# A change to a kernel

A Trainium2 kernel in Tile. Each change is traced through the code before it is run; then its result is given, and at the end why.

## The inputs

From the reference program:

~~~python
D_MODEL = 1024
BATCH = 1
SEQ = 1024
DEPTH = 1
CHUNK = 64
D_PLE = 256
N_MIXERS = 4
D_GROUP = D_MODEL // N_MIXERS
D_MIX = N_MIXERS * D_GROUP
HEAD_DIM = 64
N_GROUP_HEADS = D_GROUP // HEAD_DIM
GMLP_BLOCK = 128
DN_CONV = 4
RW_DECAY_LORA = 64
RW_AAA_LORA = 64
RW_GATE_LORA = 128
RW_LNX_EPS = 64e-5
CONF_CONV = 31
D_FF = 256 * round(8 * D_MODEL / (3 * 256))
FFN_CONV = 3
NORM_EPS = 1e-6
LN_EPS = 1e-5
A_COLS = 2 * D_GROUP
B_COLS = 4 * D_GROUP + 2 * N_GROUP_HEADS
C_COLS = 3 * D_GROUP + RW_DECAY_LORA + RW_AAA_LORA + RW_GATE_LORA
D_COLS = 2 * D_GROUP
D_IN = A_COLS + B_COLS + C_COLS + D_COLS
_first_inputs = first_inputs
_narrow_inputs = first_inputs
MEM_LEN = 256
D_MIX_2 = D_MODEL
SSD_WIDTH = D_MIX_2 // 2
SSD_HEAD_DIM = 64
SSD_HEADS = SSD_WIDTH // SSD_HEAD_DIM
SSD_GROUPS = 2
SSD_HEADS_PER_GROUP = SSD_HEADS // SSD_GROUPS
SSD_STATE = 128
SSD_CONV = 4
SSD_CHUNK = 128
SSD_XBC = SSD_WIDTH + 2 * SSD_GROUPS * SSD_STATE
S5_WIDTH = D_MIX_2 // 4
def setup_inputs(seed=0):
    out = dict(first_inputs(seed))
    for name, value in second_inputs(seed + 1).items():
        if name != "x":
            out[name + "_2"] = value
    return out
def setup_inputs(seed=0):
    import zlib
    import numpy as np
    out = dict(_drawn_inputs(seed))
    spreads = {}
    factors = {}
    for name, (base, spread) in spreads.items():
        noise = np.random.default_rng([zlib.crc32(name.encode()), seed]).standard_normal(out[name].shape)
        drawn = base * np.exp(spread * noise) if base else spread * noise
        out[name] = jnp.asarray(drawn.astype(out[name].dtype))
    for name, factor in factors.items():
        out[name] = (out[name] * factor).astype(out[name].dtype)
    return out
~~~

## The kernel

This version passes the check below. Parts that the changes do not touch are left out, as marked.

~~~python
import math
from contextlib import ExitStack
import numpy as np
import concourse.bass as bass
import concourse.tile as tile
from concourse import mybir
from concourse._compat import with_exitstack
DT = mybir.dt
F32 = DT.float32
F32R = DT.float32r
I32 = DT.int32
AF = mybir.ActivationFunctionType
ALU = mybir.AluOpType
AX = mybir.AxisListType
PSUM = bass.MemoryType.PSUM
DRAM = bass.MemoryType.DRAM
P = 128
T = 1024
D = 1024
KD = D // P
HALF = 512
Q = 256
NQ = T // Q
DFF = 2816
NF = DFF // P
ALPHA = 2.0 ** 0.25
# ... lines 27 to 34 stand in the diff
    ("lnx_g", 2), ("lnx_b", 2), ("dn_cw", 24), ("dn_o_g", 1), ("cf_cw", 62),
    ("cf_b", 2), ("cf_g", 2), ("cf_lb", 2), ("ffn_cw", 66), ("bs", 4),
    ("sd_cw", 32), ("sd_cb", 8), ("sd_nw", 4), ("s5_gb", 2), ("rg_cw", 8), ("rg_cb", 2), ("rg_ba", 2),
    ("rg_bx", 2), ("rg_lam", 2), ("ln1_g", 8), ("ln1_b", 8), ("ln2_g", 8), ("ln2_b", 8),
# ... lines 39 to 67 left out
class Emit:
    def __init__(self, ctx, tc, a, out, dbg=None):
        self.ctx, self.tc, self.nc = ctx, tc, tc.nc
        self.a, self.out = a, out
        self.dbg = dbg or {}
        self.n = 0
        self.turn = {}
# ... lines 75 to 82 stand in the diff
        return self.t(self.psp, [P, HALF], f"bank{banks[n % len(banks)]}")
    def early(self, off=200000):
        return self.tc.high_priority(off)
    def setup(self):
        nc, tc, ctx = self.nc, self.tc, self.ctx
        cp = self.cp = ctx.enter_context(tc.tile_pool(name="const", bufs=1))
        self.psp = ctx.enter_context(tc.tile_pool(name="psum", bufs=1, space=PSUM))
        self.dram = ctx.enter_context(tc.tile_pool(name="scratch", bufs=1, space=DRAM))
        self.col_t = self.t(cp, [P, NCOL], "cols")
        with self.early(300000):
# ... lines 93 to 96 left out
        self.sp = ctx.enter_context(tc.tile_pool(name="small", bufs=2))
    def k(self, name, n=None):
        if name == "ident":
            name, n = "ident4", P
        o = KOFF[name]
        return self.cst[:, o:o + (n or dict(CST)[name])]
    def col(self, name, i):
        o = COFF[name] + i
        return self.col_t[:, o:o + 1]
    def colr(self, name):
        o = COFF[name]
        return self.col_t[:, o:o + dict(COLS)[name]]
# ... lines 109 to 121 stand in the diff
            nc.vector.tensor_sub(lo[:, :n], raw[:, :n], hi[:, :n].bitcast(F32))
        return hi[:, :n], lo[:, :n]
    def mm3(self, ps, wh, wl, xh, xl, first, last, swap=False):
        mm = self.nc.tensor.matmul
        if not swap:
            mm(ps, lhsT=wh, rhs=xh, start=first, stop=False)
            mm(ps, lhsT=wh, rhs=xl, start=False, stop=False)
            mm(ps, lhsT=wl, rhs=xh, start=False, stop=last)
        else:
            mm(ps, lhsT=xh, rhs=wh, start=first, stop=False)
            mm(ps, lhsT=xh, rhs=wl, start=False, stop=False)
            mm(ps, lhsT=xl, rhs=wh, start=False, stop=last)
    def split(self, hi, lo, x):
        self.nc.scalar.copy(hi, x)
        self.nc.vector.tensor_sub(lo, x, hi.bitcast(F32))
    def rsqrt(self, v, n, pool=None, tag="rs"):
        nc = self.nc
        sp = pool or self.sp
# ... lines 140 to 144 left out
        for _ in range(3):
# ... lines 146 to 150 left out
        ps = self.psum(kind)
# ... lines 152 to 156 left out
        ps = self.psum(kind)
# ... lines 158 to 162 left out
    def expneg(self, x, n, sp, tag, pw=3, th=None, e=None):
# ... lines 164 to 166 left out
        nc.scalar.activation(th, x, AF.Tanh, scale=0.5 / 2 ** pw)
# ... lines 168 to 172 left out
        for _ in range(pw):
# ... lines 174 to 213 left out
        ps = self.bcast_tok(r, 4)
# ... lines 215 to 222 left out
    def rms_next(self, hf, acc, g, ks=range(KD)):
# ... lines 224 to 227 left out
    def gemm(self, unit, act, sink, kd=KD):
        wh, wl = unit
        wh = wh.rearrange("p (k n) -> p k n", k=kd)
        wl = wl.rearrange("p (k n) -> p k n", k=kd)
        for hf in range(2):
# ... lines 233 to 237 left out
    def phase1(self, mc):
        nc, tc = self.nc, self.tc
        with ExitStack() as st:
            hp = st.enter_context(tc.tile_pool(name="hn", bufs=1, reuse_waits="tile"))
            self.open_rstd(hp)
            act = [(self.t(hp, [P, KD, HALF], f"hi{h}", F32R), self.t(hp, [P, KD, HALF], f"lo{h}", F32R)) for h in range(2)]
            with tc.tile_pool(name="xin", bufs=1) as xp, tc.tile_pool(name="xt", bufs=2) as xt:
                one = self.t(xp, [P, 1], "one")
                nc.vector.memset(one, 1.0)
                un, xs = [], []
# ... lines 248 to 269 left out
            zp = st.enter_context(tc.tile_pool(name="zp", bufs=2, reuse_waits="tile"))
            cfp = st.enter_context(tc.tile_pool(name="cfp", bufs=1, reuse_waits="tile"))
            self.rwkv_setup(mc)
            h2 = self.proj_d(un, act, cfp, zp)
            with tc.tile_pool(name="gm", bufs=1, reuse_waits="tile") as gm:
# ... lines 275 to 299 left out
    def proj_a(self, act, cfp, zp):
# ... lines 301 to 304 left out
        for m, (dst, nw) in enumerate(((u2, 264), (v2, 256))):
            un = [self.wload(self.a["w_u" if m == 0 else "w_v"][kk], 4 * nw) for kk in range(2)]
            un = [(h.rearrange("p (k n) -> p k n", k=4), l.rearrange("p (k n) -> p k n", k=4)) for h, l in un]
            for tt in range(8):
                hf, o = tt // 4, (tt % 4) * P
                ps = self.psum("mm")
                for k in range(KD):
                    wh, wl = un[k // 4]
# ... lines 313 to 327 left out
        nc.scalar.activation(s, s, AF.Tanh, scale=math.sqrt(2.0 / math.pi))
        nc.vector.scalar_tensor_tensor(out, s, 1.0, x, op0=ALU.add, op1=ALU.mult)
    def gmlp(self, u2, v2, cfp, zp):
# ... lines 331 to 346 left out
        for q in range(4):
            sl = v2[:, 2 * q:2 * q + 2]
            nc.vector.tensor_mul(sl, sl, vgb[:, 0].unsqueeze(1).to_broadcast([P, 2, Q]))
            nc.vector.tensor_add(sl, sl, vgb[:, 1].unsqueeze(1).to_broadcast([P, 2, Q]))
        for h in range(4):
            ps = self.psum("s")
            pv = ps.rearrange("p (n d) -> p n d", n=8)
# ... lines 354 to 360 left out
                    nc.tensor.transpose(ps[:, i * P:(i + 1) * P], u2[:, hf * 4 + i, j * P:(j + 1) * P], self.k("ident"))
# ... lines 362 to 407 left out
    def conformer(self, h2, cfp, zp):
# ... lines 409 to 415 left out
        for hf in range(2):
            sl = slice(hf * HALF, (hf + 1) * HALF)
# ... lines 418 to 439 left out
    def derive(self):
        nc, cp = self.nc, self.cp
        def aff(name, mul, add):
            src = self.colr(name)
# ... lines 444 to 470 left out
    def inverse(self, nts, ip, n):
# ... lines 472 to 493 left out
        for dst, src, sc in ((x, xl, scr[0]), (xt, xlt, scr[1])):
# ... lines 495 to 517 left out
        ps = self.psum("inv")[:, :Q].rearrange("p (h n) -> p h n", h=8)
# ... lines 519 to 523 left out
        ps = self.psum("inv")[:, :Q].rearrange("p (h n) -> p h n", h=8)
# ... lines 525 to 531 left out
        for c in range(2):
# ... lines 533 to 537 left out
            nc.scalar.copy(y[64:128], ps[64:128, :Q].rearrange("p (h n) -> p h n", h=4))
            ps = self.psum("inv")
# ... lines 540 to 557 left out
    def rwkv_a(self, c, rp, lp):
        nc = self.nc
        V, A, G, PE = nc.vector, nc.scalar, nc.gpsimd, nc.tensor
        ident = self.k("ident")
        pm = self.t(rp, [P, 8, P], "rwpm", bufs=2)
        nc.sync.dma_start(pm, self.zc[:, :, c * P:(c + 1) * P].rearrange("k p t -> p k t"))
        r, k, v = pm[:, 0:2], pm[:, 2:4], pm[:, 4:6]
# ... lines 565 to 571 stand in the diff
        thw = tmp()
        for j in range(2):
            A.activation(thw[:, j], ps[:, 0, j], AF.Tanh, scale=0.5, bias=self.hw0[:, j:j + 1])
        ps = bank()
# ... lines 576 to 580 left out
        for j in range(2):
            A.activation(tha[:, j], ps[:, 0, j], AF.Tanh, scale=0.5, bias=self.ha0[:, j:j + 1])
        gate = self.t(lp, [P, 2, P], "rwgate")
        A.copy(gate, ps[:, 1])
# ... lines 585 to 587 left out
        A.activation(q, u, AF.Copy, scale=_cosh[3], bias=_cosh[2])
        V.tensor_mul(q, q, u)
        V.scalar_tensor_tensor(q, q, _cosh[1], u, op0=ALU.add, op1=ALU.mult)
        s = tmp()
        A.activation(s, u, AF.Copy, scale=_sinh[2], bias=_sinh[1])
        V.tensor_mul(s, s, u)
        V.scalar_tensor_tensor(s, s, _sinh[0], thw, op0=ALU.add, op1=ALU.mult)
        w = tmp()
        V.scalar_tensor_tensor(w, q, _cosh[0], s, op0=ALU.add, op1=ALU.subtract)
        wi = tmp()
        V.scalar_tensor_tensor(wi, q, _cosh[0], s, op0=ALU.add, op1=ALU.add)
# ... lines 599 to 609 left out
        kp = tmp()
# ... lines 611 to 615 left out
        ar = self.t(lp, [P, 2, 2, P], "rwar")
        V.tensor_mul(ar[:, :, 0], kkr, E[:, :, 0:P])
        V.tensor_mul(ar[:, :, 1], r, E[:, :, 1:P + 1])
        kh = self.t(rp, [P, 2, P], "rwkh")
        V.tensor_mul(kh, kp, Ei)
        bh = self.t(rp, [P, 2, P], "rwbh")
        V.scalar_tensor_tensor(bh, tha, 1.0, kkr, op0=ALU.add, op1=ALU.mult)
# ... lines 623 to 626 left out
        V.tensor_mul(rk, r, kp)
        ps = bank()
# ... lines 629 to 634 left out
        V.reciprocal(d2, d2)
        V.tensor_mul(bh, bh, d2)
        bv = self.t(lp, [P, 2, P], "rwbv")
        V.tensor_mul(bv, ps[:, 0], v)
        ps = bank()
        for j in range(2):
            PE.transpose(ps[:, 0, j], v[:, j], ident)
        for j in range(2):
            PE.matmul(ps[:, 1, j], lhsT=kh[:, j], rhs=dg[:, j], start=True, stop=True)
        vk = self.t(lp, [P, 2, 2, P], "rwvk")
        A.copy(vk, ps)
        bhT = self.t(lp, [P, 2, P], "rwbhT")
        ps = bank()
        for j in range(2):
            PE.matmul(ps[:, 0, j], lhsT=bh[:, j], rhs=dg[:, j], start=True, stop=True)
        A.copy(bhT, ps[:, 0])
        mp = self.cst[:, KOFF["strT"]:KOFF["strT"] + 2 * P].rearrange("p (a n) -> p a n", a=2)
        m4 = self.t(lp, [P, 4, 2, 2, P], "rwm4")
# ... lines 653 to 659 stand in the diff
            for n, cs in ((P, slice(64, P)), (64, slice(0, 64))):
                V.tensor_mul(m4[0:n, h, :, :, cs], ps[0:n, :, :, cs], mp[0:n, :, cs].unsqueeze(1).to_broadcast([n, 2, 2, 64]))
        return gate, ec, ar, bv, bhT, vk, m4
    def rwkv_c(self, parts, xt, yp, yy):
        nc = self.nc
        V, A, PE = nc.vector, nc.scalar, nc.tensor
        gate, ec, ar, bv, bhT, vk, m4 = parts
# ... lines 667 to 670 left out
        def read(a, w, x):
            ps = self.psum("cr")
            for j in range(2):
                PE.matmul(ps[:, j * P:(j + 1) * P], lhsT=ar[:, j, a], rhs=self.S[:, j], start=True, stop=False)
                for h in (2 * j, 2 * j + 1):
                    hs = slice(h * 64, (h + 1) * 64)
# ... lines 677 to 680 left out
        A.copy(r0, read(0, [m4[:, :, 0, 0]], [vT]))
        ps = self.psum("cr")
# ... lines 683 to 694 left out
    def dn_setup(self, keep, pool):
        nc = self.nc
        V, A = nc.vector, nc.scalar
        def sc(tag, n=32):
            return self.t(pool, [P, n], tag)
        def kp(tag, n=32):
            return self.t(keep, [P, n], tag)
        al = sc("dnal")
# ... lines 703 to 712 left out
        V.tensor_scalar(be, be, 0.5, 0.5, op0=ALU.mult, op1=ALU.add)
        ps = self.psum("ad")
# ... lines 715 to 736 left out
    def deltanet_a(self, c, rp, lp):
        nc = self.nc
        V, A, PE = nc.vector, nc.scalar, nc.tensor
        ident = self.k("ident")
# ... lines 741 to 750 left out
        ps = self.psum("ad")
# ... lines 752 to 768 left out
        ps = self.psum("ad")
# ... lines 770 to 777 left out
        at, nt = (self.t(lp, [P, 4, P], z) for z in ("dnat", "dnnt"))
        ps = self.psum("ad")
# ... lines 780 to 795 left out
    def deltanet_c(self, c, parts, xt, yp, ot):
        nc = self.nc
        V, A, PE = nc.vector, nc.scalar, nc.tensor
        kq, gt, d2b, oq, khT, vb, at, _ = parts
# ... lines 800 to 803 left out
        ps = self.psum("cd")
# ... lines 805 to 810 left out
        ps = self.psum("cd")
# ... lines 812 to 814 left out
        vh = self.t(yp, [P, Q], "dnvh")
        V.tensor_mul(h4(vh), h4(ps[:, :Q]), bc(d2b))
        ps = self.psum("cd")
# ... lines 818 to 833 left out
    def heads_out(self, c, ra, da, y8, yp):
        nc = self.nc
        V, A, PE = nc.vector, nc.scalar, nc.tensor
# ... lines 837 to 845 left out
        V.tensor_reduce(va, sq, axis=AX.X, op=ALU.add)
# ... lines 847 to 852 left out
        V.tensor_tensor(y8, y8, rs.unsqueeze(2).to_broadcast([P, 8, 64]), op=ALU.mult)
        ps = self.psum("ho").rearrange("p (j t) -> p j t", j=4)
        yf = y8.rearrange("p (j e) d -> p j (e d)", e=2)
        for j in range(4):
            PE.transpose(ps[:, j], yf[:, j], self.k("ident"))
        yo = self.t(yp, [P, 4, P], "yo")
        for j in range(2):
            A.activation(yo[:, 2 + j], ps[:, j], AF.Identity, scale=self.col("lnx_g", j), bias=self.col("lnx_b", j))
# ... lines 861 to 863 left out
        nc.sync.dma_start(self.od[2:6, :, c * P:(c + 1) * P].rearrange("k p t -> p k t"), yo)
    def mixers1(self):
        tc = self.tc
        with ExitStack() as st:
# ... lines 868 to 877 stand in the diff
                y8 = self.t(yp, [P, 8, 64], "y8", bufs=2)
                self.rwkv_c(ra, xt, yp, y8[:, 0:4])
                self.deltanet_c(c, da, xt, yp, y8[:, 4:8])
                with self.early(500):
                    self.heads_out(c, ra, da, y8, yp)
            for c in range(T // P):
                lp = lps[c % len(lps)]
                ra = self.rwkv_a(c, rp, lp)
                with self.early(2000):
                    da = self.deltanet_a(c, rp, lp)
                with self.early(200):
                    xt = self.inverse((ra[6][:, :, 1, 0], da[7]), ip, c)
# ... lines 890 to 902 stand in the diff
        if not isinstance(group, tuple):
            group = (group,) * -(-len(srcs) // group)
        ends = np.cumsum(group)
        for g, e in zip(ends - group, ends):
            un = [(n, srcs[n] if isinstance(srcs[n], tuple) else self.wload(srcs[n], kd * P)) for n in range(g, min(e, len(srcs)))]
            un = [(n, h.rearrange("p (k n) -> p k n", k=kd), l.rearrange("p (k n) -> p k n", k=kd)) for n, (h, l) in un]
            for hf in range(2):
                for n, wh, wl in un:
                    ps = self.psum(kind)
                    for k in range(kd):
                        self.mm3(ps, wh[:, k], wl[:, k], act[hf][0][:, k], act[hf][1][:, k], k == 0, k == kd - 1)
                    with self.early(100000):
                        sink(n, hf, ps)
    def gemm_lag(self, srcs, act, sink, lag, extra):
        un = {}
        N = srcs.shape[0]
        for i in range(N + lag):
            for n, hf in ((i, 0), (i - lag, 1)):
                if not 0 <= n < N:
                    continue
                if hf == 0:
                    o = n % (3 + extra) < 3
                    un[n] = [v.rearrange("p (k n) -> p k n", k=KD) for v in self.wload(srcs[n], KD * P, None if o else self.x4)]
                wh, wl = un[n]
                ps = self.psum("l1" if hf else "mm")
                for k in range(KD):
                    self.mm3(ps, wh[:, k], wl[:, k], act[hf][0][:, k], act[hf][1][:, k], k == 0, k == KD - 1)
                with self.early(100000):
                    sink(n, hf, ps)
    def open_mid(self):
        self.wp = self.ctx.enter_context(self.tc.tile_pool(name="wts", bufs=3, reuse_waits="tile"))
        hp = self.ctx.enter_context(self.tc.tile_pool(name="mid", bufs=1, reuse_waits="tile"))
# ... lines 935 to 939 left out
    def wout1(self):
        nc, tc = self.nc, self.tc
        with tc.tile_pool(name="wo", bufs=4, side="right", reuse_waits="tile") as wp:
# ... lines 943 to 956 left out
    def ffn(self, fp):
        nc = self.nc
        V, A = nc.vector, nc.scalar
        blocks = [(0, 2)] + [(f, 4) for f in range(2, NF, 4)]
        sx = ExitStack()
        sp = sx.enter_context(self.tc.tile_pool(name="s5m", bufs=1, side="right", reuse_waits="tile"))
        for fi, (ft, nf) in enumerate(blocks):
# ... lines 964 to 969 left out
            if last:
                sx.close()
                np_ = sx.enter_context(self.tc.tile_pool(name="nacc", bufs=1, side="right", reuse_waits="tile"))
# ... lines 973 to 1028 left out
    def ple(self, fp):
        nc = self.nc
        V, A = nc.vector, nc.scalar
        ph = self.t(fp, [P, 2, T], "phi", F32R, bufs=1)
        pl = self.t(fp, [P, 2, T], "plo", F32R, bufs=1)
        for k in range(2):
            for hf in range(2):
                sl = slice(hf * HALF, (hf + 1) * HALF)
                x = self.t(fp, [P, HALF], "t2k", bufs=4)
                nc.sync.dma_start(x, self.a["pT"][k, :, sl])
                self.split(ph[:, k, sl], pl[:, k, sl], x)
        acc = self.accs(fp)
        wp = [None, None]
        def sink(n, hf, ps):
            if n % 4 == 0 and hf == 0:
                w = self.wload(self.a["w_pp"][n // 4], 1024)
                wp[n // 4] = [v.rearrange("p (k n) -> p k n", k=2) for v in w]
            wh, wl = wp[n // 4]
# ... lines 1047 to 1049 left out
            sl = slice(hf * HALF, (hf + 1) * HALF)
            ns = slice(n % 4 * P, (n % 4 + 1) * P)
            ps2 = self.psum("s")
            for k in range(2):
                self.mm3(ps2, wh[:, k, ns], wl[:, k, ns], ph[:, k, sl], pl[:, k, sl], k == 0, k == 1)
# ... lines 1055 to 1058 left out
                self.rms_next(hf, acc[hf], "fin_g")
                for k in range(KD):
                    x = self.h[hf][:, k]
                    V.scalar_tensor_tensor(x, x, self.col("fin_g", k), self.rb[hf], op0=ALU.mult, op1=ALU.mult)
# ... lines 1063 to 1095 stand in the diff
        act = self.act
        for hf in range(2):
            nc.sync.dma_start(self.hd[hf], self.h[hf])
# ... lines 1099 to 1105 left out
        def pool(st, name, bufs):
            return st.enter_context(tc.tile_pool(name=name, bufs=bufs, side="right", reuse_waits="tile"))
        zs = ExitStack()
        zp = pool(zs, "z2", 2)
        with ExitStack() as st:
            s5 = pool(st, "s5", 1)
            rg = pool(st, "rg", 1)
# ... lines 1113 to 1118 left out
            self.s5(s5)
# ... lines 1120 to 1132 left out
            def zgemm(m, nw):
                un = [self.wload(self.a["w_z0" if m == 0 else "w_z1"][kk], 4 * nw) for kk in range(2)]
                un = [(h.rearrange("p (k n) -> p k n", k=4), l.rearrange("p (k n) -> p k n", k=4)) for h, l in un]
                for tt in range(8):
                    hf, o = tt // 4, (tt % 4) * P
                    ps = self.psum("mm")
                    for k in range(KD):
                        wh, wl = un[k // 4]
# ... lines 1141 to 1153 left out
            with tc.tile_pool(name="sdt", bufs=1, side="right", reuse_waits="tile") as tp:
# ... lines 1155 to 1175 left out
        with ExitStack() as st:
            sd = pool(st, "sd", 2)
            zgemm(1, 256)
            for j in range(2):
                for hf in range(2):
                    y = self.t(sd, [P, HALF], "sdxe")
                    nc.sync.dma_start(y.rearrange("p (s k) -> p s k", s=8), self.y5[j, :, :, hf * 64:(hf + 1) * 64])
                    hi, lo = (v[:, 4 + j].rearrange("p (k s) -> p s k", s=8) for v in act[hf])
# ... lines 1184 to 1189 left out
        hf = sl.start // HALF
        s = slice(sl.start - hf * HALF, sl.stop - hf * HALF)
        self.split(self.act[hf][0][:, k, s], self.act[hf][1][:, k, s], x)
    def rglru(self, xr, gr, big, rg):
        nc = self.nc
        V, A, PE, G = nc.vector, nc.scalar, nc.tensor, nc.gpsimd
# ... lines 1196 to 1202 left out
        sp = self.softplus(self.nlam, 2, self.sp, "rgsp")
# ... lines 1204 to 1208 left out
        for j in range(2):
# ... lines 1210 to 1213 left out
            for hf in range(2):
                sl = slice(hf * HALF, (hf + 1) * HALF)
# ... lines 1216 to 1238 left out
            for hf in range(2):
                sl = slice(hf * HALF, (hf + 1) * HALF)
# ... lines 1241 to 1243 left out
    def s5_setup(self, sp):
        nc = self.nc
        V, A, PE, G = nc.vector, nc.scalar, nc.tensor, nc.gpsimd
        NG = 16
# ... lines 1248 to 1251 left out
        def sm(tag):
# ... lines 1253 to 1302 left out
        A.activation(t, t, AF.Tanh, scale=0.5)
# ... lines 1304 to 1309 left out
        V.tensor_scalar(big, big, 0.25, None, op0=ALU.is_gt)
# ... lines 1311 to 1343 left out
        un = self.t(sp, [P, 2, NG], "s5un")
        b8 = sm("s5b8")
        V.tensor_scalar(b8, b, 8.0, None, op0=ALU.mult)
        sn, cs, _ = sincos(b8)
# ... lines 1348 to 1350 left out
        V.tensor_scalar(a8, a, 8.0, None, op0=ALU.mult)
# ... lines 1352 to 1371 left out
        ds = self.t(sp, [P, NG], "s5ds")
# ... lines 1373 to 1382 left out
    def s5_matrices(self, sp, g0, n, small):
        nc = self.nc
        V, A, PE, G = nc.vector, nc.scalar, nc.tensor, nc.gpsimd
        pw, un, bb, cx, ds = small
# ... lines 1387 to 1403 left out
        for g in range(g0, g0 + n):
            big = self.t(sp, [P, 9, 16], "s5big")
            for z in range(2):
# ... lines 1407 to 1416 left out
                x1, x2 = (cx[:, 0, g], cx[:, 1, g]) if z == 0 else (cx[:, 1, g], cx[:, 0, g])
# ... lines 1418 to 1428 left out
                    V.scalar_tensor_tensor(tl[:, P:P + 16], self.k("ident")[0:16, 0:16], ds[0:16, g:g + 1], tl[:, P:P + 16],
                                           op0=ALU.mult, op1=ALU.add)
# ... lines 1431 to 1434 left out
    def s5(self, sp):
        nc = self.nc
        V, A, PE, G = nc.vector, nc.scalar, nc.tensor, nc.gpsimd
# ... lines 1438 to 1467 left out
        y5 = self.t(sp, [P, 2, 8, P], "s5ug")
# ... lines 1469 to 1472 left out
        for hf in range(2):
# ... lines 1474 to 1490 left out
        V, A, PE, G = nc.vector, nc.scalar, nc.tensor, nc.gpsimd
# ... lines 1492 to 1499 left out
        ps = self.psum("rg")
# ... lines 1501 to 1508 left out
    def ssd(self, sp):
        nc = self.nc
        V, A, PE, G = nc.vector, nc.scalar, nc.tensor, nc.gpsimd
        ident = self.k("ident")
        dt, w0, e = self.sd_dt, self.sd_w0, self.sd_e
        eA, cd, ds = (e[:, o:o + 64].rearrange("p (c h) -> p c h", c=8) for o in (0, 64, 128))
# ... lines 1515 to 1521 left out
        for c in range(8):
# ... lines 1523 to 1581 left out
            for i in range(4):
                hi, lo = (v[:, i, o:o + P] for v in self.act[hf])
# ... lines 1584 to 1586 left out
    def x4(self, z, shape=(P, T)):
        return self.t(self.lp, shape, f"x4{z}", F32R, bufs=4)
    def x2(self, shape=(P, HALF), dt=F32):
        return self.t(self.lp, shape, "x2", dt, bufs=7)
    def y2(self, z, shape=(P, HALF)):
        return self.t(self.xs, shape, f"y2{z}", bufs=3)
    def ln_sink(self, g, b):
        nc = self.nc
        V, A, PE = nc.vector, nc.scalar, nc.tensor
        acc = {}
        def sink(n, hf, ps):
            new = self.x2 if hf else lambda: self.y2(1)
            if n == 0:
                acc[hf] = [self.x2() if hf else self.y2(0) for _ in range(3)]
            sh, s1, s2 = acc[hf]
            x = self.h[hf][:, n]
            r = new()
            nc.sync.dma_start(r, self.hd[hf, :, n])
            V.scalar_tensor_tensor(x, r, ALPHA, ps, op0=ALU.mult, op1=ALU.add)
            if n == 0:
                pm = self.psum("s")
                PE.matmul(pm, lhsT=self.k("ones"), rhs=x, start=True, stop=True)
                A.activation(sh, pm, AF.Copy, scale=1.0 / P)
            V.tensor_sub(x, x, sh)
            sq = new() if n else s2
            A.activation(sq, x, AF.Square)
            if 0 < n < KD - 1:
                V.tensor_add(s1, self.h[hf][:, 0] if n == 1 else s1, x)
                V.tensor_add(s2, s2, sq)
            elif n:
                with self.early(50000):
                    self.norm_ln(hf, [s1, x], [s2, sq], new(), g, b)
        return sink
    def norm_ln(self, hf, s1, s2, rb, g, b):
        nc = self.nc
        V, A = nc.vector, nc.scalar
# ... lines 1623 to 1625 left out
        V.tensor_scalar(m, p1, -1.0 / D, None, op0=ALU.mult)
        V.tensor_mul(v, m, m)
        V.scalar_tensor_tensor(v, p2, 1.0 / D, v, op0=ALU.mult, op1=ALU.subtract)
# ... lines 1629 to 1631 left out
        A.copy(rb, self.bcast_tok(r, 4))
        for k in range(KD):
# ... lines 1634 to 1636 left out
            A.activation(x, x, AF.Identity, scale=self.col(g, k), bias=self.col(b, k))
            self.split(self.act[hf][0][:, k], self.act[hf][1][:, k], x)
    def attend(self):
        nc, tc = self.nc, self.tc
        V, A, PE = nc.vector, nc.scalar, nc.tensor
        self.xs, self.lp = (self.ctx.enter_context(tc.tile_pool(name=z, bufs=1, side="right", reuse_waits="tile")) for z in ("xs", "late"))
# ... lines 1643 to 1702 stand in the diff
        for fb in range(8):
            fa = []
            for i in range(4):
                fa.append((self.x4(0), self.x4(1)))
            def sink(n, hf, ps, fa=fa):
                sl = slice(hf * HALF, (hf + 1) * HALF)
                x = self.y2(1)
                A.activation(x, ps, AF.Relu)
                V.tensor_mul(x, x, x)
                self.split(fa[n][0][:, sl], fa[n][1][:, sl], x)
            if fb == 0:
                self.gemm_lag(self.a["w_m1"][0:4], self.act, sink, 2, 0)
# ... lines 1715 to 1718 left out
            for u in range(4):
                wh, wl = self.wload(self.a["w_m2"][fb, u], 1024)
                wh = wh.rearrange("p (f n) -> p f n", f=4)
                wl = wl.rearrange("p (f n) -> p f n", f=4)
                for hf in range(2):
                    for dd in range(2):
                        d = u * 2 + dd
                        ps = self.psum("mm")
                        for i in range(4):
                            ns, tk = slice(dd * P, (dd + 1) * P), slice(hf * HALF, (hf + 1) * HALF)
# ... lines 1729 to 1733 left out
    def mlp_last(self, fa):
        nc = self.nc
        V, A, PE = nc.vector, nc.scalar, nc.tensor
# ... lines 1737 to 1741 left out
        for i in range(4):
            if i == 1:
                with self.early():
                    raw = self.t(self.wp, [P, 1056], "wraw")[:, :D]
# ... lines 1746 to 1751 left out
        for ts in ((0, 1), (2,), (3,), (4,), (5,), (6,), (7,)):
            ps = {(t, z): self.psum("ml") for t in ts for z in range(2)}
            ix = [(i, t, z) for i in range(4) for t in ts for z in range(2)]
            for i, t, z in ix if len(ts) > 1 else sorted(ix, key=lambda v: v[2]):
                tk, ns = slice(t * P, (t + 1) * P), slice(z * HALF, (z + 1) * HALF)
                self.mm3(ps[t, z], w[i][0][:, ns], w[i][1][:, ns], fa[i][0][:, tk], fa[i][1][:, tk], i == 0, i == 3, swap=True)
                if i == 0:
                    hf, o = t // 4, (t % 4) * P
                    for k in range(4):
                        PE.matmul(ps[t, z][:, k * P:(k + 1) * P], lhsT=self.h[hf][:, 4 * z + k, o:o + P], rhs=self.k("ident"),
                                  start=False, stop=False)
            for t in ts:
                st = self.t(self.sp, [P, 32], "rsu")[:, :12].rearrange("p (z s) -> p z s", z=2)
                with self.early(1000):
                    for z in range(2):
                        V.bn_stats(st[:, z], ps[t, z])
                    mv = self.t(self.sp, [P, 2], "xmx")
                    V.bn_aggr(mv, st)
                    va = self.t(self.sp, [P, 2], "xsm")[:, :1]
                    V.tensor_scalar(va, mv[:, 1:2], 1e-5, None, op0=ALU.add)
                    r = self.rsqrt(va, 1)
                    m = self.t(self.sp, [P, 2], "xsm")[:, :1]
                    V.scalar_tensor_tensor(m, mv[:, 0:1], -1.0, r, op0=ALU.mult, op1=ALU.mult)
                for z in range(2):
                    x = self.y2(z)
                    A.activation(x, ps[t, z], AF.Identity, scale=r, bias=m)
# ... lines 1778 to 1781 left out
def tile_two_blocks(ctx, tc, a, out, dbg=None):
    e = Emit(ctx, tc, a, out, dbg)
    e.full = dbg is None
# ... lines 1785 to 1791 stand in the diff
    e.s5_r8 = e.t(e.cp, [P, 16], "s5r8")
    def show():
        for hf in range(2):
            tc.nc.sync.dma_start(out[:, :, hf * HALF:(hf + 1) * HALF], e.h[hf])
    if dbg in ("o2",):
        e.open_mid()
        with tc.tile_pool(name="xx", bufs=1, side="right") as xp:
            for hf in range(2):
                tc.nc.sync.dma_start(e.h[hf], a["x2"][hf])
                for k in range(KD):
                    e.split(e.act[hf][0][:, k], e.act[hf][1][:, k], e.h[hf][:, k])
        e.phase2()
        for hf in range(2):
# ... lines 1805 to 1807 left out
    with tc.tile_pool(name="mc", bufs=1) as mc:
        with tc.tile_pool(name="wts1", bufs=3, reuse_waits="tile") as e.wp:
            e.phase1(mc)
        e.mixers1()
    if dbg == "o1":
        tc.nc.sync.dma_start(out, e.od.rearrange("k p t -> p k t"))
# ... lines 1814 to 1816 left out
    with tc.tile_pool(name="ffn", bufs=2, side="right", reuse_waits="tile") as fp:
        e.ffn(fp)
    with tc.tile_pool(name="ple", bufs=2, side="right", reuse_waits="tile") as fp:
# ... lines 1820 to 1829 left out
def _blocks(w, cols, kparts=1):
    K, N = w.shape
    kd = K // P
    b = w.reshape(kd, P, N // cols, cols).transpose(2, 1, 0, 3)
    if kparts > 1:
        b = b.reshape(N // cols, P, kparts, kd // kparts, cols).transpose(0, 2, 1, 3, 4)
        return np.ascontiguousarray(b).reshape(N // cols * kparts, P, -1)
    return np.ascontiguousarray(b).reshape(N // cols, P, -1)
def _lay_out(i):
# ... lines 1839 to 1841 left out
    a["xT"] = np.ascontiguousarray(x.T.reshape(KD, P, 2, HALF).transpose(2, 1, 0, 3))
    w = i["w_in"][0]
    wa, wb, wc, wd = w[:, :512], w[:, 512:1544], w[:, 1544:2568], w[:, 2568:]
    a["w_d"] = _blocks(np.concatenate([wd[:, 256:384], wd[:, 0:128], wd[:, 384:512], wd[:, 128:256]], 1), P)
    a["w_u"] = _blocks(np.concatenate([wa[:, :256], wb[:, 1024:]], 1), 264, 2)
    a["w_v"] = _blocks(wa[:, 256:], 256, 2)
    a["w_c"] = _blocks(wc, P)
    a["w_b"] = _blocks(wb[:, :1024], P)
    a["w_o"] = _blocks(i["w_out"][0], P)
    a["w_fg"] = _blocks(i["w_ffn_gate"][0], P)
    a["w_fu"] = _blocks(i["w_ffn_up"][0], P)
    wd = i["w_ffn_down"][0].reshape(NF, P, D)
    a["w_fd"] = wd[2:].reshape(5, 4, P, 4, 256).transpose(0, 3, 2, 1, 4).reshape(5, 4, P, 1024)
    a["w_fd2"] = wd[:2].reshape(2, P, 2, 512).transpose(2, 1, 0, 3).reshape(2, P, 1024)
    a["w_pg"] = _blocks(i["w_ple_gate"][0], P)
    a["w_pp"] = _blocks(i["w_ple_proj"][0], 512)
    a["pT"] = i["p"][0, 0].T.reshape(2, P, T)
    w = i["w_in_2"][0]
    z, xbc, dt, u5, xg = w[:, :512], w[:, 512:1536], w[:, 1536:1544], w[:, 1544:1800], w[:, 1800:]
    a["w_x"] = _blocks(xbc, P)
    a["w_z0"] = _blocks(np.concatenate([z[:, :256], dt], 1), 264, 2)
    a["w_z1"] = _blocks(z[:, 256:], 256, 2)
# ... lines 1864 to 1873 stand in the diff
    a["w_m2l"] = i["mlp_w2_2"][0][28 * P:].reshape(4, P, D)
    a["ln3"] = np.stack([i["ln3_g_2"][0], i["ln3_b_2"][0]])
    a["rg_w"] = np.stack([i["rg_wa_2"][0], i["rg_wx_2"][0]])
    lam = np.stack([i["s5_lam_re_2"][0].T, i["s5_lam_im_2"][0].T], 1)
# ... lines 1878 to 1881 left out
    cr, ci = (i[f"s5_c_{r}_2"][0].transpose(2, 0, 1) for r in ("re", "im"))
    a["s5_c"] = np.concatenate([np.stack([cr, ci], 1), np.stack([ci, cr], 1)], 0)
    a["s5_ds"] = np.tile(i["s5_d_2"][0].reshape(16, 16).T, (8, 1))
    a["s5_gw"] = i["s5_glu_w_2"][0].reshape(2, P, 256).transpose(1, 0, 2)
# ... lines 1886 to 1888 left out
    c = {
        "mix_g": i["norm_mix_g"][0], "ffn_g": i["norm_ffn_g"][0], "ple_g": i["norm_ple_g"][0], "fin_g": i["final_norm_g"],
        "rw_mu": i["rw_mu"][0], "rw_w0": i["rw_w0"][0], "rw_a0": i["rw_a0"][0], "rw_k_k": i["rw_k_k"][0], "rw_k_a": i["rw_k_a"][0],
        "rw_r_k": i["rw_r_k"][0].reshape(-1), "lnx_g": i["rw_lnx_g"][0], "lnx_b": i["rw_lnx_b"][0],
        "dn_cw": i["dn_conv_w"][0].reshape(-1), "dn_o_g": np.tile(i["dn_o_g"][0], 2), "cf_cw": i["cf_conv_w"][0].reshape(-1),
        "cf_b": i["cf_conv_b"][0], "cf_g": i["cf_ln_g"][0], "cf_lb": i["cf_ln_b"][0], "ffn_cw": i["ffn_conv_w"][0].reshape(-1),
        "bs": i["gmlp_b_s"][0].reshape(-1),
        "sd_cw": i["ssd_conv_w_2"][0].reshape(-1), "sd_cb": i["ssd_conv_b_2"][0], "sd_nw": i["ssd_norm_w_2"][0],
        "s5_gb": i["s5_glu_b_2"][0], "rg_cw": i["rg_conv_w_2"][0].reshape(-1), "rg_cb": i["rg_conv_b_2"][0],
        "rg_ba": i["rg_ba_2"][0].reshape(-1), "rg_bx": i["rg_bx_2"][0].reshape(-1), "rg_lam": i["rg_lambda_2"][0],
        "ln1_g": i["ln1_g_2"][0], "ln1_b": i["ln1_b_2"][0], "ln2_g": i["ln2_g_2"][0], "ln2_b": i["ln2_b_2"][0],
# ... lines 1900 to 1924 left out
~~~

## The check

Each version is built for the chip and then run in the instruction-level simulator with its race detector on. The run must end, and the outputs must be finite and agree with the reference within bounds. A version can fail by a data race, a semaphore race, a deadlock, NaN or inf, wrong values, a read of memory that it has not written, or a refusal by the build. The simulator fills memory that was never written with NaN and refuses most reads of bytes that still belong to an earlier tile. Tile gives a tile its slot at its first write; tiles of one tag take their slots in the order in which the code first writes them, while other ready work may be reordered; a deadlock over slots is found when the kernel is built.

## Change 1, to the kernel above

~~~diff
--- before.py
+++ after.py
@@ -27,8 +27,7 @@
 K0 = 2.0 ** 56
 CW = math.exp(-0.5) / 2.0
 KAPPA = math.exp(-CW)
-LEAD = 4
-KVC = 2
+LEAD = 2
 COLS = [
     ("mix_g", 8), ("ffn_g", 8), ("ple_g", 8), ("fin_g", 8), ("rw_mu", 8),
     ("rw_w0", 2), ("rw_a0", 2), ("rw_k_k", 2), ("rw_k_a", 2), ("rw_r_k", 2),
@@ -75,8 +74,8 @@
     def t(self, pool, shape, tag, dt=F32, **kw):
         self.n += 1
         return pool.tile(list(shape), dt, tag=tag, name=f"{tag}_{self.n}", **kw)
-    RINGS = {"mm": "01", "l1": "4567", "s": "23", "cf": "45", "ar": "23", "as": "0", "at": "3", "ad": "4", "inv": "56", "cr": "72", "cd": "1", "ho": "2", "kv": "0", "wo": "04",
-             "s5": "34567", "s5m": "67", "dn": "0145", "ml": "234567", "rg": "2", "sa": "34", "sb": "562", "so": "7", "sc": "23", "pv": "45", "tp": "67"}
+    RINGS = {"mm": "01", "l1": "4567", "s": "23", "cf": "45", "ar": "23", "ad": "4", "inv": "56", "cr": "7", "cd": "1", "ho": "2", "kv": "0", "wo": "04",
+             "s5": "34567", "s5m": "67", "dn": "0145", "ml": "234567", "rg": "2", "sa": "34", "sb": "562", "so": "7", "sc": "0123", "tp": "67"}
     def psum(self, kind):
         banks = self.RINGS[kind]
         n = self.turn[kind] = self.turn.get(kind, -1) + 1
@@ -109,13 +108,13 @@
     def row(self, name):
         o = ROFF[name]
         return self.row_t[:, o:o + dict(ROWS)[name]]
-    def wload(self, src, n, new=None):
+    def wload(self, src, n, new=None, width=1056):
         nc = self.nc
         with self.early():
-            raw = self.t(self.wp, [P, 1056], "wraw")
+            raw = self.t(self.wp, [P, width], "wraw")
             nc.sync.dma_start(raw[:, :n], src)
             if new is None:
-                hi, lo = (self.t(self.wp, [P, 1056], z, F32R) for z in ("whi", "wlo"))
+                hi, lo = (self.t(self.wp, [P, width], z, F32R) for z in ("whi", "wlo"))
             else:
                 hi, lo = new(0), new(1)
             nc.scalar.copy(hi[:, :n], raw[:, :n])
@@ -565,7 +564,7 @@
         def tmp():
             return self.t(rp, [P, 2, P], "rwt", bufs=7)
         def bank():
-            return self.psum("ar" if c < 4 else "as").rearrange("p (z j t) -> p z j t", z=2, j=2)
+            return self.psum("ar").rearrange("p (z j t) -> p z j t", z=2, j=2)
         ps = bank()
         for j in range(2):
             PE.matmul(ps[:, 0, j], lhsT=self.rw_wa[0:64, j * P:(j + 1) * P], rhs=pm[0:64, 6], start=True, stop=True)
@@ -653,7 +652,7 @@
         G.memset(m4.rearrange("p h b a n -> p (h b a) n")[64:128, :, 0:64], 0.0)
         for h in range(4):
             j, R = h // 2, slice(64 * (h % 2), 64 * (h % 2) + 64)
-            ps = self.psum("ar" if c < 4 else "at").rearrange("p (b a n) -> p b a n", b=2, a=2)
+            ps = self.psum("ar").rearrange("p (b a n) -> p b a n", b=2, a=2)
             for b, lh in enumerate((kh, bh)):
                 PE.matmul(ps[:, b, :, 64:128], lhsT=lh[R, j], rhs=ar[R, j, :, 64:128], start=True, stop=True)
                 PE.matmul(ps[0:64, b, :, 0:64], lhsT=lh[R, j, 0:64], rhs=ar[R, j, :, 0:64], start=True, stop=True)
@@ -868,10 +867,12 @@
             def pool(name, bufs, **kw):
                 return st.enter_context(tc.tile_pool(name=name, bufs=bufs, reuse_waits="tile", **kw))
             rp = pool("rp", 1)
-            lps = [pool(f"lp{i}", 1) for i in (2, 0, 1)]
-            lps = [lps[1], lps[2], lps[0]]
+            lps = [pool(f"lp{i}", 1) for i in range(LEAD + 1)]
             ip = pool("ip", 2)
             yp = pool("yp", 1)
+            self.wp = pool("kv", 2, side="right")
+            fill = self.kv(self.wp) if self.full else iter(())
+            next(fill, None)
             todo = []
             def close():
                 c, ra, da, xt = todo.pop(0)
@@ -890,13 +891,10 @@
                 todo.append((c, ra, da, xt))
                 if len(todo) > LEAD:
                     close()
-                if c == KVC:
-                    with tc.tile_pool(name="kv", bufs=2, side="right", reuse_waits="tile") as self.wp:
-                        if self.full:
-                            self.kv(self.wp)
-                    lps += [pool(f"lp{i}", 1, side="right") for i in (3, 4)]
+                if c > 0: next(fill, None)
             while todo:
                 close()
+                next(fill, None)
     def gemm_group(self, srcs, act, sink, kd=KD, group=3, kind="mm"):
         if not isinstance(srcs, list):
             srcs = [srcs[i] for i in range(srcs.shape[0])]
@@ -1063,33 +1061,50 @@
         self.gemm_group(self.a["w_pg"], self.act, sink, group=(2, 2, 2, 2))
     def kv(self, kp):
         nc = self.nc
-        if True:
-            mh = self.t(kp, [P, KD, Q], "memh", F32R, bufs=1)
-            ml = self.t(kp, [P, KD, Q], "meml", F32R, bufs=1)
-            for k in range(KD):
-                x = self.t(kp, [P, Q], "memx")
-                nc.sync.dma_start(x, self.a["memT"][:, k])
-                self.split(mh[:, k], ml[:, k], x)
-            for n in range(8):
-                wh, wl = self.wload(self.a["w_k"][n], KD * P)
+        mh = self.t(kp, [P, KD, Q], "memh", F32R, bufs=1)
+        ml = self.t(kp, [P, KD, Q], "meml", F32R, bufs=1)
+        for k in range(0, KD, 2):
+            x = self.t(kp, [P, 2, Q], "kvy")
+            nc.sync.dma_start(x, self.a["memT"][:, k:k + 2])
+            self.split(mh[:, k:k + 2], ml[:, k:k + 2], x)
+        def head(w, h):
+            hi, lo = (self.t(kp, [P, 2, Q], z, F32R, bufs=1) for z in ("kvh", "kvl"))
+            for e in range(2):
+                wh, wl = self.wload(self.a[w][2 * h + e], D, width=D)
                 ps = self.psum("kv")[:, :Q]
                 for k in range(KD):
                     ks = slice(k * P, (k + 1) * P)
                     self.mm3(ps, wh[:, ks], wl[:, ks], mh[:, k], ml[:, k], k == 0, k == KD - 1)
-                y = self.t(kp, [P, Q], "kvy")
+                self.split(hi[:, e], lo[:, e], ps)
+            return hi, lo
+        for h in range(4):
+            yield
+            hi, lo = head("w_k", h)
+            un = [self.wload(self.a["w_q"][2 * h + e], D, width=D) for e in range(2)]
+            for d in range(0, KD, 2):
+                ps = self.psum("kv").rearrange("p (a m) -> p a m", a=2)
+                for a in range(2):
+                    ds = slice((d + a) * P, (d + a + 1) * P)
+                    for e in range(2):
+                        self.mm3(ps[:, a], un[e][0][:, ds], un[e][1][:, ds], hi[:, e], lo[:, e], e == 0, e == 1)
+                y = self.t(kp, [P, 2, Q], "kvy")
                 nc.scalar.copy(y, ps)
-                nc.sync.dma_start(self.kd[n], y)
-            for n in range(4):
-                un = [self.wload(self.a["w_vv"][2 * n + kk], 4 * Q) for kk in range(2)]
-                for m in range(2):
-                    ps = self.psum("kv")[:, :Q]
-                    for k in range(KD):
-                        wh, wl = un[k // 4]
-                        ks, ms = slice(k % 4 * Q, (k % 4 + 1) * Q), slice(m * P, (m + 1) * P)
-                        self.mm3(ps, wh[:, ks], wl[:, ks], mh[:, k, ms], ml[:, k, ms], k == 0, k == KD - 1, swap=True)
-                    y = self.t(kp, [P, Q], "kvy")
+                nc.sync.dma_start(self.gd[h // 2, :, d:d + 2, h % 2 * Q:(h % 2 + 1) * Q], y)
+        for h in range(4):
+            yield
+            hi, lo = head("w_vv", h)
+            un = [self.wload(self.a["w_xo"][2 * h + e], D, width=D) for e in range(2)]
+            for m in range(2):
+                ms = slice(m * P, (m + 1) * P)
+                for z in range(2):
+                    zs = slice(z * HALF, (z + 1) * HALF)
+                    ps = self.psum("kv")
+                    for e in range(2):
+                        self.mm3(ps, hi[:, e, ms], lo[:, e, ms], un[e][0][:, zs], un[e][1][:, zs], e == 0, e == 1)
+                    y = self.t(kp, [P, HALF], "kvy")
                     nc.scalar.copy(y, ps)
-                    nc.sync.dma_start(self.vd[m, :, n * Q:(n + 1) * Q], y)
+                    nc.sync.dma_start(self.vwd[4 * z:4 * z + 4, :, (2 * h + m) * P:(2 * h + m + 1) * P].rearrange("n p c -> p n c"),
+                                      y.rearrange("p (n c) -> p n c", n=4))
     def phase2(self):
         nc, tc = self.nc, self.tc
         V, A, G = nc.vector, nc.scalar, nc.gpsimd
@@ -1643,60 +1658,39 @@
         self.gemm_lag(self.a["w_o2"], self.act, self.ln_sink("ln1_g", "ln1_b"), 4, 3)
         for hf in range(2):
             nc.sync.dma_start(self.hd[hf], self.h[hf])
-        for hf, h in [(hf, h) for hf in range(2) for h in range(4)]:
-            kr = self.y2(0, (P, 2, Q))
-            nc.sync.dma_start(kr, self.kd[2 * h:2 * h + 2].rearrange("k p m -> p k m"))
-            kh, kl = (self.x2((P, 2, Q), F32R) for _ in range(2))
-            self.split(kh, kl, kr)
-            vr = self.y2(0, (P, 2, Q))
-            nc.sync.dma_start(vr, self.vd[:, :, h * Q:(h + 1) * Q].rearrange("k p m -> p k m"))
-            vh, vl = (self.x2((P, 2, Q), F32R) for _ in range(2))
-            self.split(vh, vl, vr)
-            qh, ql = (self.x4(0, (P, 2, HALF)) for _ in range(2))
-            for n in range(2):
-                wh, wl = (v.rearrange("p (k n) -> p k n", k=KD) for v in self.wload(self.a["w_q"][2 * h + n], KD * P))
-                ps = self.psum("mm")
+        for hp in range(2):
+            un = [self.wload(self.gd[hp, :, 2 * b:2 * b + 2].rearrange("p k n -> p (k n)"), D, self.x4 if hp == 0 or b == 3 else None)
+                  for b in range(4)]
+            un = [[v.rearrange("p (k n) -> p k n", k=2) for v in u] for u in un]
+            for t in range(8):
+                hf, ls = t // 4, slice(t % 4 * P, (t % 4 + 1) * P)
+                ah, al = self.act[hf]
+                ps = self.psum("sc")
                 for k in range(KD):
-                    self.mm3(ps, wh[:, k], wl[:, k], self.act[hf][0][:, k], self.act[hf][1][:, k], k == 0, k == KD - 1)
+                    wh, wl = (v[:, k % 2] for v in un[k // 2])
+                    self.mm3(ps, wh, wl, ah[:, k, ls], al[:, k, ls], k == 0, k == KD - 1, swap=True)
+                ps = ps.rearrange("p (a m) -> p a m", a=2)
                 with self.early(100000):
-                    A.copy(qh[:, n], ps)
-                    V.tensor_sub(ql[:, n], ps, qh[:, n].bitcast(F32))
-            pt = [self.x4(1, (P, 2, HALF)) for _ in range(2)]
-            for l2 in range(2):
-                ps = self.psum("sc").rearrange("p (a m) -> p a m", a=2)
-                for a in range(2):
-                    ls = slice((2 * l2 + a) * P, (2 * l2 + a + 1) * P)
-                    for k in range(2):
-                        PE.matmul(ps[:, a], lhsT=qh[:, k, ls], rhs=kh[:, k], start=k == 0, stop=False)
-                        PE.matmul(ps[:, a], lhsT=qh[:, k, ls], rhs=kl[:, k], start=False, stop=False)
-                        PE.matmul(ps[:, a], lhsT=ql[:, k, ls], rhs=kh[:, k], start=False, stop=k == 1)
-                mx = self.t(self.sp, [P, 2], "xmx")
-                V.tensor_reduce(mx, ps, axis=AX.X, op=ALU.max)
-                V.tensor_scalar(mx, mx, -1.0 / 16, None, op0=ALU.mult)
-                pr = self.y2(1, (P, 2, Q))
-                sm = self.t(self.sp, [P, 2], "xsm")
-                for a in range(2):
-                    A.activation(pr[:, a], ps[:, a], AF.Exp, scale=1.0 / 16, bias=mx[:, a:a + 1], accum_out=sm[:, a:a + 1])
-                V.reciprocal(sm, sm)
-                for a in range(2):
-                    V.tensor_scalar(pr[:, a], pr[:, a], sm[:, a:a + 1], None, op0=ALU.mult)
-                ps = self.psum("tp").rearrange("p (m l) -> p m l", m=2)
-                for a in range(2):
-                    for m in range(2):
-                        PE.transpose(ps[:, m, a * P:(a + 1) * P], pr[:, a, m * P:(m + 1) * P], self.k("ident"))
-                sl = slice(l2 * Q, (l2 + 1) * Q)
-                A.copy(pt[0][:, :, sl], ps)
-                V.tensor_sub(pt[1][:, :, sl], ps, pt[0][:, :, sl].bitcast(F32))
-            for d in range(2):
-                ps = self.psum("pv")
-                ds_ = slice(d * P, (d + 1) * P)
-                for m in range(2):
-                    self.mm3(ps, vh[:, m, ds_], vl[:, m, ds_], pt[0][:, m], pt[1][:, m], m == 0, m == 1)
-                A.copy(self.h[hf][:, 2 * h + d], ps)
-            if h == 3:
-                for k in range(KD):
-                    self.split(self.act[hf][0][:, k], self.act[hf][1][:, k], self.h[hf][:, k])
-        self.gemm_lag(self.a["w_xo"], self.act, self.ln_sink("ln2_g", "ln2_b"), 5, 3)
+                    mx = self.t(self.sp, [P, 2], "xmx")
+                    V.tensor_reduce(mx, ps, axis=AX.X, op=ALU.max)
+                    V.tensor_scalar(mx, mx, -1.0 / 16, None, op0=ALU.mult)
+                    pr = self.y2(1, (P, 2, Q))
+                    sm = self.t(self.sp, [P, 2], "xsm")
+                    for a in range(2):
+                        A.activation(pr[:, a], ps[:, a], AF.Exp, scale=1.0 / 16, bias=mx[:, a:a + 1], accum_out=sm[:, a:a + 1])
+                    V.reciprocal(sm, sm)
+                    for a in range(2):
+                        V.tensor_scalar(pr[:, a], pr[:, a], sm[:, a:a + 1], None, op0=ALU.mult)
+                pt = self.psum("tp").rearrange("p (k l) -> p k l", k=4)
+                for k in range(4):
+                    PE.transpose(pt[:, k], pr[:, k // 2, k % 2 * P:(k % 2 + 1) * P], self.k("ident"))
+                with self.early(100000):
+                    if hp == 0:
+                        A.copy(self.h[hf][:, 0:4, ls], pt)
+                    else:
+                        self.split(ah[:, 0:4, ls], al[:, 0:4, ls], self.h[hf][:, 0:4, ls])
+                        self.split(ah[:, 4:8, ls], al[:, 4:8, ls], pt)
+        self.gemm_lag(self.vwd, self.act, self.ln_sink("ln2_g", "ln2_b"), 5, 3)
     def mlp(self):
         nc, tc = self.nc, self.tc
         V, A, PE = nc.vector, nc.scalar, nc.tensor
@@ -1785,7 +1779,7 @@
     e.setup()
     e.derive()
     for n, sh in (("zc", [8, P, T]), ("zb", [8, P, T]), ("zx", [8, P, T]), ("zz", [8, P, HALF]), ("ud", [Q, 8, P]), ("yd", [Q, 8, P]),
-                  ("kd", [8, P, Q]), ("vd", [2, P, D]), ("hd", [2, P, KD, HALF]), ("od", [8, P, T]), ("y5", [2, P, 8, P]),
+                  ("gd", [2, P, KD, HALF]), ("vwd", [8, P, D]), ("hd", [2, P, KD, HALF]), ("od", [8, P, T]), ("y5", [2, P, 8, P]),
                   ("s5m", [P, 16, 7 * P]), ("s5t", [16, 16, 2 * P])):
         setattr(e, n, e.t(e.dram, sh, n))
     e.dt = e.t(e.cp, [P, 8, 8], "dt")
@@ -1864,10 +1858,10 @@
     a["w_5"] = _blocks(u5, P)
     a["w_r"] = _blocks(xg, P)
     a["w_o2"] = _blocks(i["w_out_2"][0], P)
-    a["w_q"] = _blocks(i["xa_wq_2"][0], P)
+    a["w_q"] = i["xa_wq_2"][0].T.reshape(8, P, D)
     a["w_k"] = _blocks(i["xa_wk_2"][0], P)
-    a["w_vv"] = _blocks(i["xa_wv_2"][0], 256, 2)
-    a["w_xo"] = _blocks(i["xa_wo_2"][0], P)
+    a["w_vv"] = _blocks(i["xa_wv_2"][0], P)
+    a["w_xo"] = i["xa_wo_2"][0].reshape(8, P, D)
     a["memT"] = i["mem_2"][0].T.reshape(KD, P, 256).transpose(1, 0, 2)
     a["w_m1"] = _blocks(i["mlp_w1_2"][0], P)
     a["w_m2"] = i["mlp_w2_2"][0][:28 * P].reshape(7, 4, P, 4, 256).transpose(0, 3, 2, 1, 4).reshape(7, 4, P, 1024)
~~~

### Trace

1. The hunks in order.
- `LEAD` 4→2, `KVC` removed.
- `RINGS`: "as", "at", "pv" dropped; "cr" 72→7, "sc" 23→0123.
- `wload` gains `width`.
- `rwkv_a` uses "ar" (banks 2, 3) for every c.
- `mixers1`: three `lp` pools; one right-side "kv" pool; `kv` becomes a generator.
- `kv` writes `gd` and `vwd` in place of `kd` and `vd`.
- `attend` scores against `gd`, keeps probabilities in `self.h`/`self.act`, then runs `gemm_lag(self.vwd, ...)`.
- DRAM tiles and the layouts of `w_q`, `w_vv`, `w_xo` change.

2. Does three `lp` pools suffice? c=0, 1, 2 use lps[0], [1], [2]. After c=2 is appended, `len(todo)` is 3 > 2, so `close()` consumes c=0. Then c=3 takes lps[0], whose readers all stand earlier in the code. c=7 takes lps[1], last owned by c=4, closed after c=6 was appended. The spacing fits. In code order two later inversions stand between `xt` from `ip` and its last reader; formerly four did. Its tag lines are left out, and the need only shrinks.

3. Does the generator finish? It has eight yields. The first `next` performs the `memT` load and stops at the first yield. Eight more are needed. `if c > 0: next(fill, None)` gives 7 (c=1..7). Two entries remain in `todo`, so the `while` gives 2 more. That is 9 against 8; the ninth meets the default `None`. The last "w_vv" head is therefore emitted before the pools close.

4. PSUM in the mixers. Bank 0 serves only "kv", 1 "cd", 2 and 3 "ar", 2 also "ho", 4 "ad", 5 and 6 "inv", 7 "cr". Could sharing bank 2 between "ar" and "ho" deadlock? Code order on bank 2 is ar(0..2), ho(0), ar(3), and so on. `heads_out(0)` depends on `rwkv_c` and `deltanet_c` of c=0, which come earlier in the code, and its bank is read by the `A.activation` lines before the next "ar" tile. The rwkv_a body already ran with ring "23" for c<4, so its own alternation is possible. No cycle.

5. "cr" with one bank: would two live tiles block each other? `A.copy(r0, read(0, ...))` consumes the first tile before `ps = self.psum("cr")` writes the second. The rest of `rwkv_c` (683–694) is left out; a tile held across another there could deadlock, if its last read depended on the later tile, but nothing printed shows one.

6. "kv" pool size per partition: memh and meml 8192 B each = 16384; wraw, whi, wlo 4096×2 each = 24576; kvh, kvl 2048 each = 4096; kvy 2048×2 = 4096. The total is 49152 B. The old pool was 16384 + 6×4224 + 2×1024 + 2×1024 = 45824 B beside three `lp` pools, and later five `lp` pools stood alone. Growth at the old kv moment is 3328 B, while two `lp` pools go: a pool holds at least rwm4 8192, rwar 2048, rwvk 2048, rwgate, rwbv, rwbhT 1024 each, dnat and dnnt 2048 each = 19456 plus unseen tiles. Two come to at least 38912. The full total cannot be formed; a refusal remains possible only through unseen sizes.

7. Slots in `kv`. `head` loads two weights (both slots), then `un` loads two more after the head's matmuls release them; those matmuls precede in code. `kvh`/`kvl` with bufs=1 are rewritten by the next head's `split` after the G or VW matmuls, also earlier in code. "kvy" is 2048 B in both shapes. `self.split(hi[:, e], lo[:, e], ps)` on VectorE has one PSUM input and one SBUF input, which the Trainium skill's PSUM page allows (at most one tensor input from PSUM).

8. Values of `gd`. `w_k[2h+e]` gives lhsT [D part, 128 head dims], rhs `mh[:, k]` [D part, 256], so `hi[:, e]` is K transposed, [dim, mem]. `w_q = ....T.reshape(8, P, D)` puts head dims on partitions and D on the free axis; lhsT `un[e][0][:, ds]` with rhs `hi[:, e]` gives [128 inputs, 256 mem], summed over e. It is stored at `gd[h // 2, :, d:d+2, h % 2 * Q:...]`. For h=3, d=6 that is gd[1, :, 6:8, 256:512], in bounds. Two groups share one bank: does the second `start` spoil the first? The a=0 group is complete before a=1 starts; the PSUM page states that `first_mm` clears bits, not data. Harmless.

9. Values of `vwd`. V transposed sits in `hi`; lhsT `hi[:, e, ms]`, rhs `un[e][:, zs]` with `w_xo[2h+e]` of matching head dims yields [128 mem, 512 out]. The store puts output block n=4z+i, partition mem, columns (2h+m)·128+c; h=3, m=1 ends at 1024. In `gemm_lag`, k = 2h+m and lhsT `wh[:, k]` is [mem, 128 out], so `act[:, k]` must be probabilities [mem, tokens] for (h, m).

10. Attention. `un` views the 1024 columns as [2, 512]; `swap=True` makes lhsT `ah[:, k, ls]` (128 tokens), rhs [P, 512], one full bank. Columns are two heads by 256. Softmax retains scale 1/16. `pt[:, k]` transposes head k//2, half k%2: index 2a+m, going to act 0:4 for hp=0 and 4:8 for hp=1. That matches step 9.

11. Is `act` overwritten too soon? In hp=0 the result is parked in `self.h[hf][:, 0:4, ls]`, after the `hd` store is traced. In hp=1 the splits write `ah[..., ls]` after the matmuls of the same t, the last readers of that token slice. These orders are traced RAW/WAR dependencies, so `early` cannot invert them. The split shapes are [P, 4, 128] throughout. `ln_sink` later writes `h` and re-reads `hd`.

12. x4 rotation, bufs=4 per tag. `w_o2` uses three (slots 0, 1, 2); hp=0 takes 3, 0, 1, 2; hp=1 b=3 takes 3, after hp=0's t=7; `vwd` n=3, 4, 5 take 0, 1, 2. hp=1 b=0..2 hold the three whi slots, and n=0 waits for them. At most six weights are live with lag 5: i=6 loads only after (0, hf=1) is emitted at i=5. All waits point backward.

13. Remaining names. `self.vwd.shape[0]` needs a shape on the tile; other tiles are used as access patterns directly. Any use of `kd`, `vd` or removed rings in left-out lines cannot be seen. `gd` and `vwd` are wholly written: h pairs by d pairs, and z by (h, m).

14. Weighing. No certain fault appears. The riskiest access is the in-place overwrite of `act` in hp=1, closed by the parking line `A.copy(self.h[hf][:, 0:4, ls], pt)` and by token slices `ls` that later trips do not read. Residual risk is SBUF space, then "cr" with one bank. The version is expected to pass.

Verdict before the run: it passes the check (chance of passing: 84 in 100).

### Result

The version passed the check. It also gave the right result on a Trainium2 chip.

## Why change 1 passed

A near version produced NaN or inf:

~~~text
NonfiniteError: vwd_26_108 has 32768 nan elements, 25%
~~~

From that version to this one:

~~~diff
--- before.py
+++ after.py
@@ -873,4 +873,5 @@
             self.wp = pool("kv", 2, side="right")
             fill = self.kv(self.wp) if self.full else iter(())
+            next(fill, None)
             todo = []
             def close():
@@ -891,7 +892,8 @@
                 if len(todo) > LEAD:
                     close()
-                next(fill, None)
+                if c > 0: next(fill, None)
             while todo:
                 close()
+                next(fill, None)
     def gemm_group(self, srcs, act, sink, kd=KD, group=3, kind="mm"):
         if not isinstance(srcs, list):
~~~

The easiest place to break was the count of `next(fill, None)` calls. `kv` has eight `yield` lines reached, four per `for h in range(4)` loop, so nine calls are needed to run it to the end. The code, not a skill page, sets this rule: what a generator has not yielded past is never emitted, and Tile does not complain.

The passing version makes 1 call before the loop, 7 under `if c > 0`, and 2 in `while todo`, since `LEAD = 2` leaves two entries. That is ten; the default `None` absorbs the tenth.

The near version called once per `c`, eight times, and never in `while todo`. Its eighth call stopped at the last `yield`, so `head("w_vv", 3)` and its stores were missing. Those stores fill columns `(2 * h + m) * P`, for h=3 columns 768 to 1023, in all eight blocks. `gemm_lag(self.vwd, ...)` loads one block of 128×1024 = 131072 elements, of which 128×256 = 32768 were unwritten. That is exactly the message's 25%. The added calls, above all `next(fill, None)` after `close()`, prevent it.

The trace in hindsight. The forecast was right. Step 3 decided it: after the first `next`, eight more are needed and 7 + 2 = 9 are made; step 13's "wholly written" rests on that count. Step 14 named the `act` overwrite as the riskiest access, while the near version broke at the call count, which step 3 had already closed.

The pass settles the doubts left open: SBUF space in step 6, the single "cr" bank in step 5, and `self.vwd.shape[0]` and old names in step 13. Steps 2, 5, 6 and 13 rested partly on left-out lines. The chip run also gave the right result.

To carry over. When emission moves into a Python generator stepped from a pipelined loop, count the calls, including those in the drain loop, against yields plus one, and check that the last segment's stores cover every slice read later.
